# A change to a kernel

A Trainium2 kernel in raw Bass for eight cores. Each change is traced through the code before it is run; then its result is given, and at the end why.

## The inputs

From the reference program:

~~~python
D_MODEL = 1024
BATCH = 8
SEQ = 4096
DEPTH = 1
CHUNK = 64
D_MIX = D_MODEL
EPS = 1e-6
NEG_INF = -1e30
ATTN_WIDTH = D_MIX // 2
ATTN_HEAD_DIM = 64
ATTN_Q_HEADS = ATTN_WIDTH // ATTN_HEAD_DIM
ATTN_KV_HEADS = 2
ATTN_GROUP = ATTN_Q_HEADS // ATTN_KV_HEADS
WINDOW = 128
WINDOW_CHUNKS = WINDOW // CHUNK
ROPE_THETA = 10000.0
HGRN_WIDTH = D_MIX - ATTN_WIDTH
HGRN_EXPAND = 128
HGRN_HEADS = HGRN_WIDTH // HGRN_EXPAND
HGRN_KEY_DIM = HGRN_EXPAND
HGRN_VAL_DIM = HGRN_WIDTH // HGRN_HEADS
D_FF = 2816
FFN_RES_WEIGHT = 0.5
N_SUBLAYERS = 3
N_MOD = 3 * N_SUBLAYERS
PROJ_WIDTHS = (ATTN_WIDTH, ATTN_KV_HEADS * ATTN_HEAD_DIM, ATTN_KV_HEADS * ATTN_HEAD_DIM,
               HGRN_WIDTH, HGRN_WIDTH, HGRN_WIDTH, HGRN_WIDTH)
PROJ_OFFSETS = tuple(int(o) for o in np.cumsum(PROJ_WIDTHS)[:-1])
D_PROJ = int(sum(PROJ_WIDTHS))
kernel_name = "hybrid_swa_sink_hgrn2_macaron_block"
def setup_inputs(seed: int = 0) -> dict:
    key = jax.random.key(seed)
    ks = jax.random.split(key, 16)
    f32 = jnp.float32
    x = jax.random.normal(ks[0], (BATCH, SEQ, D_MODEL), f32)
    c = jax.random.normal(ks[1], (BATCH, D_MODEL), f32)
    offset = jax.random.randint(ks[2], (BATCH, 1), 0, 64, dtype=jnp.int32) * CHUNK
    positions = (offset + jnp.arange(SEQ, dtype=jnp.int32)[None, :]).astype(jnp.int32)
    w_cond = jax.random.normal(ks[3], (DEPTH, D_MODEL, N_MOD * D_MODEL), f32) * (0.5 * D_MODEL ** -0.5)
    b_cond = jax.random.normal(ks[4], (DEPTH, N_MOD * D_MODEL), f32) * 0.01
    norm_pre = 1.0 + 0.02 * jax.random.normal(ks[5], (DEPTH, N_SUBLAYERS, D_MODEL), f32)
    norm_post = 1.0 + 0.02 * jax.random.normal(ks[6], (DEPTH, N_SUBLAYERS, D_MODEL), f32)
    ffn_w_in = jax.random.normal(ks[7], (DEPTH, 2, D_MODEL, 2 * D_FF), f32) * (D_MODEL ** -0.5)
    ffn_w_out = jax.random.normal(ks[8], (DEPTH, 2, D_FF, D_MODEL), f32) * (D_FF ** -0.5)
    w_mix_in = jax.random.normal(ks[9], (DEPTH, D_MODEL, D_PROJ), f32) * (D_MODEL ** -0.5)
    w_mix_out = jax.random.normal(ks[10], (DEPTH, D_MIX, D_MODEL), f32) * (D_MIX ** -0.5)
    attn_sinks = jax.random.normal(ks[11], (DEPTH, ATTN_Q_HEADS), f32)
    hgrn_lb_logits = 1.0 + 0.1 * jax.random.normal(ks[12], (DEPTH + 1, HGRN_WIDTH), f32)
    hgrn_gnorm = 1.0 + 0.02 * jax.random.normal(ks[13], (DEPTH, HGRN_VAL_DIM), f32)
    return {"x": x, "c": c, "positions": positions, "w_cond": w_cond, "b_cond": b_cond,
            "norm_pre": norm_pre, "norm_post": norm_post, "ffn_w_in": ffn_w_in,
            "ffn_w_out": ffn_w_out, "w_mix_in": w_mix_in, "w_mix_out": w_mix_out,
            "attn_sinks": attn_sinks, "hgrn_lb_logits": hgrn_lb_logits, "hgrn_gnorm": hgrn_gnorm}
~~~

## The kernel

This version passes the check below. Parts that the changes do not touch are left out, as marked.

~~~python
import numpy as np
from contextlib import ExitStack
import ml_dtypes
import concourse.bass as bass
import concourse.mybir as mybir
from concourse.bass_utils import run_bass_kernel_spmd
F32 = mybir.dt.float32
BF16 = mybir.dt.bfloat16
I32 = mybir.dt.int32
AF = mybir.ActivationFunctionType
ALU = mybir.AluOpType
AX = mybir.AxisListType
S = 4096
D = 1024
DFF = 2816
NF = DFF // 128
TB = 512
# ... lines 18 to 30 left out
LAST = NJ - 1
MIX_LAG = 3
NBK = [len(blks) for _, blks in JOBS]
def mixer_of(j):
    m = j - MIX_LAG
# ... lines 36 to 48 stand in the diff
OI = {}
RI = {}
for _j in range(NJ):
    for _f, _i in SEQ[_j]:
        GI[_j, _f, _i] = len(GI) + 1
    for _n in range(2):
        for _i in range(NBK[_j]):
            for _t in range(4):
                OI[_j, _n, _i, _t] = len(OI) + 1
    for _i in range(NBK[_j]):
        for _t in range(4):
            RI[_j, _i, _t] = len(RI) + 1
CI = {}
for _j in range(NJ):
    for _n, _i, _c in STEPS[_j]:
        if _i == NBK[_j] - 1 and _c < 5 and not (_j == LAST and _n == 1):
            CI[_j, _n, _c] = len(CI) + 1
NORMS = [("F", 0, 0), ("F", 0, 1), ("F", 1, 0), ("F", 1, 1), ("F", 2, 0)]
for _j in range(2, LAST):
    if next_mixer(_j) is not None:
        NORMS.append(("M", next_mixer(_j)))
    NORMS.append(("F", _j + 1, 0))
NQ = {key: q for q, key in enumerate(NORMS)}
MODS = [1, 0, 2, 4, 3, 5, 7, 6, 8]
MI = {v: i for i, v in enumerate(MODS)}
# ... lines 74 to 101 left out
FSQ = {1: {47: 0, 48: 1, 50: 2, 51: 3}, 2: {47: 0, 48: 1, 53: 2, 54: 3}}
MIX_CASTS = {(1, 1): "F", (1, 5): "V", (1, 9): "G", (1, 13): "Q", (1, 17): "Y", (1, 20): "K", (1, 32): "O0", (3, 2): "O1"}
CASTS = {3: (5, 8, 11, 14, 17, 20), 4: (2, 6, 10, 13, 16, 19), 5: (2, 6, 10, 14, 18)}
WHEN = {}
for _at, _tab in (("pe", PE_AT), ("act", ACT_AT), ("dve", DVE_AT)):
# ... lines 107 to 112 stand in the diff
def exi(tile, kb):
    return 2 * tile + kb
class Land:
    def __init__(self, h):
        self.h = h
# ... lines 118 to 121 left out
def build():
# ... lines 123 to 148 left out
    with ExitStack() as es:
        V, A, G_, P, SP = nc.vector, nc.scalar, nc.gpsimd, nc.tensor, nc.sync
        def sem(name):
            return es.enter_context(nc.semaphore(name))
        s_gate, s_up, s_out, s_chunk = sem("gate"), sem("up"), sem("out_bank"), sem("out_chunk")
        s_tT, s_mod = sem("norm_transposed"), sem("mod_matmul")
        s_pf, s_pv, s_pg, s_py, s_qk = sem("proj_f"), sem("proj_v"), sem("proj_g"), sem("proj_y"), sem("proj_qk")
        s_qT, s_sc, s_at = sem("qk_transposed"), sem("scores"), sem("attn_pv")
        s_kT, s_ub, s_rs, s_oo = sem("k2_transposed"), sem("state_add"), sem("rec_scores"), sem("rec_out")
        s_cT, s_yo = sem("cat_transposed"), sem("mix_out")
        s_tanh, s_osq, s_xsq, s_hev = sem("gate_tanh"), sem("out_square"), sem("x_square"), sem("h_moved")
        s_ft, s_vc, s_gt, s_ln = sem("f_tanh"), sem("v_moved"), sem("g_tanh"), sem("log_f")
        s_vb, s_qc, s_ex = sem("attn_v_moved"), sem("qkT_moved"), sem("probs")
        s_yt, s_ee, s_xx, s_k2, s_sb = sem("y_tanh"), sem("exp_b"), sem("exp_minus_b"), sem("k2_moved"), sem("state_moved")
        s_sq, s_cc, s_ysq, s_misc_a = sem("rec_square"), sem("catT_moved"), sem("mix_square"), sem("act_setup")
        s_tg, s_act, s_ob, s_oeps, s_ores = sem("gate_silu"), sem("ffn_act"), sem("out_scaled"), sem("out_eps"), sem("out_res")
        s_xeps, s_xn, s_hev0 = sem("x_eps"), sem("x_normed"), sem("h0_moved")
        s_ff, s_gu, s_gs, s_scan = sem("forget"), sem("g_silu"), sem("g_scaled"), sem("log_cumsum")
        s_rope, s_den, s_cat = sem("rope"), sem("attn_den"), sem("attn_cat")
# ... lines 168 to 173 stand in the diff
        d_brow, d_npo, d_ropest = sem("ld_brow"), sem("ld_npo"), sem("st_rope")
        d_wf1 = sem("cast_wf1")
        d_wm = {g: sem("cast_wm" + g) for g in MG}
        d_fw = [Land(sem("fw%d" % i)) for i in range(6)]
        d_fp = [Land(sem("fp%d" % i)) for i in range(6)]
        d_wb = [Land(sem("wb%d" % i)) for i in range(6)]
        d_stg = [Land(sem("stg%d" % i)) for i in range(8)]
        d_xin = [Land(sem("xin%d" % i)) for i in range(2)]
        d_xre = [Land(sem("xre%d" % i)) for i in range(2)]
        d_xob = [Land(sem("xob%d" % i)) for i in range(2)]
        d_ob = [Land(sem("ob%d" % i)) for i in range(8)]
        d_om = [Land(sem("om%d" % i)) for i in range(4)]
        d_mw = [Land(sem("mw%d" % i)) for i in range(3)]
        d_mk, d_cs = Land(sem("mk")), Land(sem("cs"))
        ps = es.enter_context(nc.psum_tensor("psum_all", [128, 8 * 512], F32))
        ps16 = ps.bitcast(BF16)
        def bank(b, n=1):
            return ps[:, b * 512:(b + n) * 512]
        def bank16(b):
            return ps16[:, b * 1024:(b + 1) * 1024]
        X0, X1, Y0, Y1 = 4, 5, 6, 7
# ... lines 195 to 223 left out
        bcol = take("bcol", [128, 9, 8], F32)
        onesf = take("onesf", [128, 128], F32)
        a_col = take("a_col", [128, 3, 8], F32)
        sh_col = take("sh_col", [128, 3, 8], F32)
        Gt = take("G", [128, 3, D], BF16)
        fw = [take("fw%d" % i, [128, 2048], BF16) for i in range(5)]
        act0 = take("act", [128, NF, TB], BF16)
        hF = take("hF", [128, 8, TB], BF16)
# ... lines 232 to 238 left out
        R = pos[0]
# ... lines 240 to 278 left out
        stg = [at("stg%d" % i, [128, 2, D], F32, R + o) for i, o in enumerate(stg_off)]
        hF2 = at("hF2", [128, 8, TB], BF16, R + 36864)
        fw.append(at("fw5", [128, 2048], BF16, R + 45056))
        acc = at("acc", [128, D], F32, R + 49152)
        brow = at("brow", [128, D], F32, R + 53248)
        npo = at("npo", [128, D], F32, R + 57344)
        rc = at("rc", [128, NT, 32], F32, R + 61440)
        act1 = at("act2", [128, NF, TB], BF16, R + 65536)
        ob2_off = R + 88064
        for i in range(4):
            ob.append(at("obb%d" % i, [128, D], F32, ob2_off + 4096 * i))
# ... lines 290 to 298 left out
        hFs, acts = (hF, hF2), (act0, act1)
# ... lines 300 to 308 left out
        for v in MODS[2:]:
            for q in range(4):
                n = (MI[v] - 2) * 4 + q
                s_ = (3, 4, 5, 0)[n % 4]
                mod_land[v, q] = (stg[s_],) + d_stg[s_].next()
        p = 0
        for j in range(NJ):
# ... lines 316 to 327 left out
            elif j == MIX_END - 1:
# ... lines 329 to 332 left out
        def released(j, c):
            if c < NF:
                return s_up, GI[j, c, NBK[j] - 1]
            n, ci = divmod(c - NF, 6)
# ... lines 337 to 340 left out
        for q in range(len(NORMS)):
            for tt in range(4):
# ... lines 343 to 345 left out
                elif NORMS[q][0] == "F" and NORMS[q][1] >= 3 and tt >= 2:
# ... lines 347 to 359 left out
        for n, key in enumerate(order):
# ... lines 361 to 366 left out
            elif was[0] == "O":
# ... lines 368 to 396 left out
        def pe():
            modn = [0]
            hlast = [0]
            def norm_T(q, halves, banks):
                for d2, b in zip(halves, banks):
                    for tt in range(4):
                        P.wait_ge(s_xn, q * 4 + tt + 1)
                        for i in range(2):
                            mt = P.transpose(bank16(b)[:, i * 512 + tt * 128:i * 512 + (tt + 1) * 128],
                                             xn[tt][:, (2 * d2 + i) * 128:(2 * d2 + i + 1) * 128], ident[:])
                    mt.then_inc(s_tT, 1)
                hlast[0] = hev(q, 7 if q else 3)
            def mod_matmuls(v, banks):
                n = modn[0]
                if n >= 2:
                    P.wait_ge(s_modc, n)
                    P.wait_ge(s_hev, hlast[0])
                P.wait_ge(s_acc, 16 * (MI[v] + 1))
                if v % 3 != 2:
                    for c in range(8):
                        mt = P.matmul(bank(banks[0])[:, c:c + 1], lhsT=acc[:, c * 128:(c + 1) * 128], rhs=onesf[:, 0:1], start=True, stop=True)
                else:
                    for hf in range(2):
# ... lines 420 to 425 stand in the diff
            def gate(j, f, i, p):
                gi = GI[j, f, i]
                h = hFs[i]
                wt, land, value = FW[j, f]
                w3 = wt[:].rearrange("p (k c) -> p k c", c=256)
                P.wait_ge(land, value)
                b = 2 * (p % 2)
                if p >= 2:
                    P.wait_ge(s_tg, gi - 2)
# ... lines 435 to 447 stand in the diff
                mt.then_inc(s_gate, 1)
            def up(j, f, i, p):
                gi = GI[j, f, i]
                h = hFs[i]
                w3 = FW[j, f][0][:].rearrange("p (k c) -> p k c", c=256)
                b = 2 * (p % 2)
                if p >= 2:
                    P.wait_ge(s_act, gi - 2)
# ... lines 456 to 461 stand in the diff
            def out_free(j, n, i, tt):
                if n or i:
                    k = OI[j, 0, i - 1, tt] if n == 0 else OI[j, 1, i - 1, tt] if i else OI[j, 0, NBK[j] - 1, tt]
                    P.wait_ge(s_osq, k)
                    P.wait_ge(s_ob, k)
                else:
                    f, b = SEQ[j][-2 + tt // 2]
                    P.wait_ge(s_act if tt % 2 else s_tg, GI[j, f, b])
            def out_chunk(j, n, i, ci, half):
                f0, f1 = OUT_SPLIT[ci]
                wt, land, value = FW[j, NF + n * 6 + ci]
# ... lines 473 to 476 left out
                for tt in (2 * half, 2 * half + 1):
                    if ci == 0:
                        out_free(j, n, i, tt)
                    for f in range(f0, f1):
                        mt = P.matmul(bank(tt), lhsT=acts[i][:, f, tt * 128:(tt + 1) * 128], rhs=wt[:, (f - f0) * 512:(f - f0 + 1) * 512],
                                      start=(f == 0), stop=(f == NF - 1))
# ... lines 483 to 486 left out
            def out_tile(j, tt):
                out_free(j, 1, 0, tt)
                for ci, (f0, f1) in enumerate(OUT_SPLIT):
                    wt, land, value = FW[j, NF + 6 + ci]
                    P.wait_ge(land, value)
                    for f in range(f0, f1):
                        mt = P.matmul(bank(tt), lhsT=acts[0][:, f, tt * 128:(tt + 1) * 128], rhs=wt[:, (f - f0) * 512:(f - f0 + 1) * 512],
                                      start=(f == 0), stop=(f == NF - 1))
                mt.then_inc(s_out, 1)
            def feat(b, m, name, c, done):
# ... lines 497 to 500 left out
                mt.then_inc(done, 1)
            def tokn(b, m, name, tt, done):
# ... lines 503 to 506 left out
                mt.then_inc(done, 1)
            def qk_proj(m, tt):
# ... lines 509 to 512 left out
                for k in range(8):
                    P.matmul(bank(X0), lhsT=hM[:, k, tt * 128:(tt + 1) * 128], rhs=wq[:, k, :], start=(k == 0), stop=(k == 7))
# ... lines 515 to 517 left out
            def qk_T(T):
                P.wait_ge(s_rope, 6 * (T + 1))
                P.wait_ge(s_vb, T + 1)
                for k in range(5):
                    mt = P.transpose(bank16(X0)[:, k * 128:(k + 1) * 128], qkr[:, k * 128:(k + 1) * 128], ident[:])
                mt.then_inc(s_qT, 1)
            def scores(T):
                P.wait_ge(s_qc, T + 1)
                for kb, b in (((0, X0), (1, Y0)) if T else ((1, Y0),)):
# ... lines 527 to 537 left out
            def attn_pv(T):
                P.wait_ge(s_ex, exi(T, 1))
                kbs = (0, 1) if T else (1,)
                for hh in range(8):
                    g, k = hh // 4, hh % 4
                    for n, kb in enumerate(kbs):
                        mt = P.matmul(bank(X0 + g)[:, k * 65:(k + 1) * 65], lhsT=PTs[:, g, kb, k * 128:(k + 1) * 128],
                                      rhs=vbe[(T - 1 + kb) % 3][:, g, :], start=(n == 0), stop=(n == len(kbs) - 1))
                mt.then_inc(s_at, 1)
            def k2_T(C):
                P.wait_ge(s_k2t, C + 1)
                for t in range(4):
                    mt = P.transpose(bank16(Y1)[:, t * 128:(t + 1) * 128], k2T[:, t * 128:(t + 1) * 128], ident[:])
                mt.then_inc(s_kT, 1)
            def state_add(C):
# ... lines 553 to 556 left out
                for t in range(4):
                    for a in range(2):
                        mt = P.matmul(bank(X0 + a)[:, t * 128:(t + 1) * 128], lhsT=k2[a * 64:(a + 1) * 64, t, :],
# ... lines 560 to 581 left out
            def cat_T(T):
                tt = T % 4
                for k in range(8):
                    mt = P.transpose(bank16(Y1)[:, k * 128:(k + 1) * 128], cat[:, tt, k * 128:(k + 1) * 128], ident[:])
                mt.then_inc(s_cT, 1)
            def mix_out(T):
                P.wait_ge(s_cc, T + 1)
                for n, name in enumerate(("O0", "O1")):
                    wt, land, value = MW[T // 4, name]
                    P.wait_ge(land, value)
                    for k in range(8):
                        mt = P.matmul(bank(X0 + n), lhsT=catT[:, k, :], rhs=wt[:, k, :], start=(k == 0), stop=(k == 7))
                mt.then_inc(s_yo, 1)
            def behind(j, h):
                m, mn = mixer_of(j), next_mixer(j)
                if m is not None:
# ... lines 598 to 642 left out
                    if t is not None:
                        if t:
                            P.wait_ge(s_ym, T0 + t)
                        elif mn is not None:
                            P.wait_ge(s_hev, hev(NQ["M", mn], 7))
# ... lines 648 to 650 left out
                if mn is not None:
                    T0 = 4 * mn
                    t = WHEN.get(("pe", "F", h))
                    if t is not None:
                        if t:
                            P.wait_ge(s_ft, T0 + t)
                        else:
                            P.wait_ge(s_hev, hev(NQ["M", mn], 7))
                        feat(Y0, mn, "F", t, s_pf)
                kind, d2s = PE_NORM.get(h, (None, None))
                if kind == "M" and mn is not None:
                    q = NQ["M", mn]
                    if d2s[0] == 0:
                        if m is not None:
                            P.wait_ge(s_st, 8 * (4 * m + 4))
                        else:
                            mods_free()
                            P.wait_ge(s_hev, hlast[0])
                        norm_T(q, d2s, (X0, X1))
                    elif d2s[0] == 2:
# ... lines 671 to 673 left out
                    else:
                        P.wait_ge(s_hev, hev(q, 1))
                        norm_T(q, d2s, (X0,))
                elif kind == "F" and j < LAST:
                    q = NQ["F", j + 1, 0]
                    if d2s[0] == 0:
                        if j < MIX_LAG:
                            mods_free()
                        P.wait_ge(s_hev, hlast[0])
# ... lines 683 to 685 left out
                    elif d2s[0] == 1:
# ... lines 687 to 689 left out
                    else:
                        if m is not None:
                            P.wait_ge(s_ym, 4 * m + 4)
                        norm_T(q, d2s, (X0, X1))
                if mn is not None and h in PE_V:
                    tt = PE_V[h]
                    P.wait_ge(s_hev, hev(NQ["F", j + 1, 0], 2 * tt + 1))
                    tokn((Y1, Y0, X0, X1)[tt], mn, "V", tt, s_pv)
# ... lines 698 to 700 left out
                        P.wait_ge(s_vc, 4 * mn + tt + 1)
                    else:
                        P.wait_ge(s_gu, 4 * mn + tt - 1)
                    tokn((Y1, Y0)[tt % 2], mn, "G", tt, s_pg)
            P.wait_ge(d_ident, 16)
# ... lines 706 to 719 stand in the diff
                        if j == 0:
                            P.wait_ge(s_hev0, 4)
                        norm_T(q, (0, 1, 2, 3), (X0, X1, Y0, Y1))
                    if i == NBK[j] - 1:
                        behind(j, 2 * f + 1)
                        if (j, "g", f) in MOD_PE:
                            mod_matmuls(MOD_PE[j, "g", f], (X0, X1))
                for s, (n, i, ci) in enumerate(STEPS[j]):
                    if j == LAST and n == 1:
                        out_tile(j, ci)
                    elif NBK[j] == 1:
# ... lines 731 to 737 left out
                    if (j, "o", s) in MOD_PE:
                        mod_matmuls(MOD_PE[j, "o", s], (X0, X1))
        def actp():
            A.dma_start(out=ccol[:], in_=ccol_d).then_inc(d_ccol, 16)
            A.dma_start(out=ident[:], in_=ident_d).then_inc(d_ident, 16)
            A.dma_start(out=bcol[:], in_=bcol_d).then_inc(d_cols, 16)
            A.dma_start(out=npre[:], in_=npre_d).then_inc(d_cols, 16)
            A.wait_ge(d_ccol, 16)
            A.activation(out=ca[:], in_=ccol[:], func=AF.Tanh, scale=0.5).then_inc(s_misc_a, 1)
            def x_square(q, tt):
                t, land, value = XIN[q, tt]
                A.wait_ge(land, value)
                if q:
                    A.wait_ge(s_tT, 4 * q)
                A.activation(out=xn[tt][:], in_=t[:], func=AF.Square, accum_out=st[(4 * q + tt) % 8][:, 0:1]).then_inc(s_xsq, 1)
            def h_move(q, dcs, h, k):
                for dc in dcs:
                    d2, i = divmod(dc, 2)
                    b = NORM_BANK[NORMS[q][0] if q != 0 and not (NORMS[q][0] == "F" and NORMS[q][2] == 1) else "first"][d2]
                    A.wait_ge(s_tT, 4 * q + d2 + 1)
                    A.activation(out=h[:, dc, :], in_=bank16(b)[:, i * 512:(i + 1) * 512], func=AF.Identity,
                                 scale=a_col[:, k, dc:dc + 1], bias=sh_col[:, k, dc:dc + 1]).then_inc(s_hev, 1)
# ... lines 760 to 774 left out
            def before(j, h):
                m, mn = mixer_of(j), next_mixer(j)
                if m is not None:
# ... lines 778 to 802 left out
                    if t is not None:
                        T = T0 + t
                        A.wait_ge(s_qT, T + 1)
                        A.activation(out=qkT[T % 3][:], in_=bank16(X0)[:, 0:640], func=AF.Copy).then_inc(s_qc, 1)
                    t = WHEN.get(("act", "ex", h))
                    if t is not None:
                        T = T0 + t
                        for kb in ((0, 1) if T else (1,)):
                            A.wait_ge(s_sc, exi(T, kb))
                            parts = ((0, 128, 0, 64), (64, 128, 64, 128)) if kb == 0 else ((0, 64, 0, 64), (0, 128, 64, 128))
                            b = X0 if kb == 0 else Y0
# ... lines 814 to 826 left out
                    if t is not None:
                        A.wait_ge(s_kT, T0 + t + 1)
                        A.activation(out=k2[:], in_=bank16(Y1)[:, 0:512].rearrange("p (t d) -> p t d", d=128), func=AF.Copy).then_inc(s_k2, 1)
# ... lines 830 to 842 left out
                    if t is not None:
                        A.wait_ge(s_cT, T0 + t + 1)
                        A.activation(out=catT[:], in_=bank16(Y1).rearrange("p (j t) -> p j t", t=128), func=AF.Copy).then_inc(s_cc, 1)
                    t = WHEN.get(("act", "ysq", h))
                    if t is not None:
# ... lines 848 to 850 left out
                        A.activation(out=junk[:], in_=bank(X0, 2), func=AF.Square,
                                     accum_out=yst(T0 + t)[:, 0:1]).then_inc(s_ysq, 1)
                if mn is not None:
                    t = WHEN.get(("act", "ft", h))
                    if t is not None:
# ... lines 856 to 859 left out
                        elif C:
# ... lines 861 to 863 left out
                    if t is not None:
                        x_square(NQ["M", mn], t)
                kind, d0, d1 = ACT_H.get(h, (None, 0, 0))
                if kind == "M" and mn is not None:
                    h_move(NQ["M", mn], range(d0, d1), hM, 1)
                elif kind == "F" and j < LAST:
                    h_move(NQ["F", j + 1, 0], range(d0, d1), hF, 0 if JOBS[j + 1][0] == 0 else 2)
                if h in FSQ[NBK[j]] and j < LAST:
                    x_square(NQ["F", j + 1, 0], FSQ[NBK[j]][h])
                if j < LAST and NBK[j + 1] == 2 and h in (60, 62, 64):
                    x_square(NQ["F", j + 1, 1], (h - 60) // 2)
                if mn is not None:
                    if h in ACT_V:
                        tt = ACT_V[h]
                        A.wait_ge(s_pv, 4 * mn + tt + 1)
                        A.activation(out=vt[:, tt, :], in_=bank((Y1, Y0, X0, X1)[tt]), func=AF.Copy).then_inc(s_vc, 1)
# ... lines 880 to 886 left out
            def g_tanh(n):
# ... lines 888 to 891 left out
                elif n:
# ... lines 893 to 895 left out
            def setup(j, f):
# ... lines 897 to 900 left out
                    A.activation(out=esink[:], in_=esink[:], func=AF.Exp).then_inc(s_misc_a, 1)
                if j == 0 and f == 9:
                    A.wait_ge(s_rt, 18)
                    A.activation(out=kf[:], in_=rc[:], func=AF.Sin).then_inc(s_misc_a, 1)
# ... lines 905 to 914 stand in the diff
                        before(j, 2 * f)
# ... lines 916 to 922 stand in the diff
                        setup(j, f)
                for s, (n, i, ci) in enumerate(STEPS[j]):
                    if NBK[j] == 1:
                        before(j, 44 + 2 * s)
# ... lines 927 to 931 left out
                    elif ci == 5:
                        for tt in range(4):
                            out_square(j, n, i, tt)
        def dve():
            V.memset(negc[:], -SHIFT).then_inc(s_setup, 1)
            V.memset(mhalf[:], -0.5).then_inc(s_setup, 1)
            V.memset(onesf[:], 1.0).then_inc(s_setup, 1)
            V.wait_ge(s_misc_a, 1)
            V.scalar_tensor_tensor(out=ca[:], in0=ca[:], scalar=1.0, in1=ccol[:], op0=ALU.add, op1=ALU.mult).then_inc(s_setup, 1)
            V.wait_ge(s_setup, 4)
            V.tensor_scalar(out=ca[:], in0=ca[:], scalar1=0.5, scalar2=None, op0=ALU.mult).then_inc(s_setup, 1)
            def x_eps(q, tt):
                n = 4 * q + tt
                V.wait_ge(s_xsq, n + 1)
                t = st[n % 8]
                V.tensor_scalar(out=t[:, 1:2], in0=t[:, 0:1], scalar1=D * EPS, scalar2=None, op0=ALU.add).then_inc(s_xeps, 1)
            def x_norm(q, tt):
                n = 4 * q + tt
                V.wait_ge(s_xpw, n + 1)
                V.tensor_scalar(out=xn[tt][:], in0=XIN[q, tt][0][:], scalar1=st[n % 8][:, 1:2], scalar2=32.0,
# ... lines 952 to 963 stand in the diff
                        else:
                            V.wait_ge(s_acc, n - 1)
                            V.scalar_tensor_tensor(out=dst, in0=src, scalar=ca[:, kk:kk + 1], in1=dst, op0=ALU.mult, op1=ALU.add).then_inc(s_acc, 1)
            def mod_fin(v, banks):
                k = v // 3
                n = MI[v]
                V.wait_ge(s_mod, n + 1)
                if v % 3 == 1:
                    V.wait_ge(d_cols, 32)
                    V.scalar_tensor_tensor(out=a_col[:, k, :], in0=bank(banks[0])[:, 0:8], scalar=1.0, in1=bcol[:, v, :],
                                           op0=ALU.add, op1=ALU.add).then_inc(s_setup, 1)
                    colsum[0] += 1
                    V.wait_ge(s_setup, colsum[0])
                    V.tensor_tensor(out=a_col[:, k, :], in0=a_col[:, k, :], in1=npre[:, k, :], op=ALU.mult).then_inc(s_modc, 1)
                elif v % 3 == 0:
                    V.wait_ge(d_cols, 32)
                    V.tensor_tensor(out=sh_col[:, k, :], in0=bank(banks[0])[:, 0:8], in1=bcol[:, v, :], op=ALU.add).then_inc(s_modc, 1)
                else:
                    V.wait_ge(d_brow, 16 * (k + 1))
                    V.wait_ge(d_npo, 16 * (k + 1))
                    for hf in range(2):
                        c = slice(hf * 512, (hf + 1) * 512)
                        V.tensor_tensor(out=brow[:, c], in0=bank(banks[hf]), in1=brow[:, c], op=ALU.add).then_inc(s_setup, 1)
                    colsum[0] += 2
                    V.wait_ge(s_setup, colsum[0])
                    rw = (1.0 if k == 1 else 0.5) * 32.0
                    V.scalar_tensor_tensor(out=Gt[:, k, :], in0=brow[:], scalar=rw, in1=npo[:], op0=ALU.mult, op1=ALU.mult).then_inc(s_modc, 1)
            colsum = [5]
            def silu(j, f, i, p):
# ... lines 993 to 995 left out
                V.scalar_tensor_tensor(out=t[:], in0=t[:], scalar=1.0, in1=bank(2 * (p % 2)), op0=ALU.add, op1=ALU.mult).then_inc(s_tg, 1)
# ... lines 997 to 1002 left out
            def out_scale(j, n, i, tt):
# ... lines 1004 to 1011 left out
                if n == 1:
                    e = est[(RI[j, i, tt] - 1) % 8]
                    V.tensor_scalar(out=e[:, 2:3], in0=e[:, 0:1], scalar1=e[:, 1:2], scalar2=D * EPS, op0=ALU.add, op1=ALU.add).then_inc(s_oeps, 1)
            def out_res(j, i, tt):
# ... lines 1016 to 1021 left out
                if j < LAST:
                    V.scalar_tensor_tensor(out=o[:], in0=o[:], scalar=e[:, 2:3], in1=x[:], op0=ALU.mult, op1=ALU.add).then_inc(s_ores, 1)
                else:
                    for c in (slice(0, 512), slice(512, 1024)):
                        V.scalar_tensor_tensor(out=o[:, c], in0=o[:, c], scalar=e[:, 2:3], in1=x[:, c], op0=ALU.mult, op1=ALU.add).then_inc(s_ores, 1)
            def scan(C):
                c = C % 4
                V.wait_ge(s_ln, C // 4 + 1)
                V.tensor_tensor_scan(out=lb[:, c, :], data0=rmask[:], data1=lb[:, c, :], initial=0.0, op0=ALU.mult, op1=ALU.add).then_inc(s_scan, 1)
            def rope(T):
# ... lines 1032 to 1040 left out
                qk3 = bank(X0, 2)[:, 0:640].rearrange("p (h d) -> p h d", d=64)
# ... lines 1042 to 1051 left out
                V.tensor_tensor(out=o3[:, :, 32:64], in0=ra, in1=rb, op=ALU.add).then_inc(s_rope, 1)
            def attn_norm(T):
# ... lines 1054 to 1058 left out
                o4 = bank(X0, 2).rearrange("p (b c) -> p b c", c=512)[:, :, 0:260].rearrange("p b (h e) -> p b h e", e=65)
                V.tensor_tensor(out=d[:, 0, :].rearrange("p (b h) -> p b h", h=4), in0=o4[:, :, :, 64],
                                in1=esink[:].rearrange("p (b h) -> p b h", h=4), op=ALU.add).then_inc(s_den, 1)
# ... lines 1062 to 1067 left out
            def q_tilde(C):
                V.wait_ge(s_yt, C + 1)
                V.scalar_tensor_tensor(out=ta[:], in0=ta[:], scalar=1.0, in1=bank(Y0), op0=ALU.add, op1=ALU.mult).then_inc(s_q1, 1)
# ... lines 1071 to 1088 left out
            def state(C):
# ... lines 1090 to 1095 left out
                for n in range(8):
                    src = carry[:, c, :] if n == 0 else Sf[:, n - 1, :]
                    dst = carry[:, c, :] if n == 7 else Sf[:, n, :]
# ... lines 1099 to 1102 left out
                    V.scalar_tensor_tensor(out=dst, in0=src, scalar=dec[:, c, n:n + 1],
                                           in1=bank(X0 + n % 2)[:, (n // 2) * 128:(n // 2 + 1) * 128],
                                           op0=ALU.mult, op1=ALU.add).then_inc(s_st, 1)
# ... lines 1106 to 1109 left out
            def rec_sum(C):
                o = ost[C % 2]
                V.wait_ge(s_sq, C + 1)
                V.tensor_reduce(out=o[:, 0:4], in_=osq[:].rearrange("p (t e) -> p t e", e=128), axis=AX.X, op=ALU.add).then_inc(s_red, 1)
                V.wait_ge(s_red, C + 1)
                V.tensor_scalar(out=o[:, 4:8], in0=o[:, 0:4], scalar1=128 * EPS, scalar2=None, op0=ALU.add).then_inc(s_reps, 1)
# ... lines 1116 to 1124 left out
            def mix_scale(T):
# ... lines 1126 to 1128 left out
                V.tensor_tensor(out=om[T % 4], in0=bank(X0, 2), in1=Gt[:, 1, :], op=ALU.mult).then_inc(s_ym, 1)
                e = yst(T)
                V.tensor_scalar(out=e[:, 2:3], in0=e[:, 0:1], scalar1=D * EPS, scalar2=None, op0=ALU.add).then_inc(s_yeps, 1)
            def mix_res(T):
# ... lines 1133 to 1136 left out
                V.scalar_tensor_tensor(out=om[T % 4], in0=om[T % 4], scalar=yst(T)[:, 2:3], in1=x[:], op0=ALU.mult, op1=ALU.add).then_inc(s_yres, 1)
            def forget(C):
# ... lines 1139 to 1142 left out
                V.tensor_scalar(out=ff[:, c, :], in0=ta[:], scalar1=c01[:, 1, c:c + 1], scalar2=c01[:, 0, c:c + 1],
                                op0=ALU.mult, op1=ALU.add).then_inc(s_ff, 1)
            def g_gate(n):
                tt = n % 4
                V.wait_ge(s_gt, n + 1)
                V.scalar_tensor_tensor(out=gu[:], in0=gu[:], scalar=1.0, in1=bank((Y1, Y0)[tt % 2]), op0=ALU.add, op1=ALU.mult).then_inc(s_gu, 1)
# ... lines 1149 to 1153 left out
            def rope_tables(part):
                n = [(0, 6, 12)[part]]
                def done(mt):
# ... lines 1157 to 1166 left out
                if part == 0:
                    V.wait_ge(d_rope_in, 32)
                    done(V.tensor_copy(out=posf[:], in_=posi[:]))
                    done(V.tensor_tensor(out=ang[:], in0=posf[:].unsqueeze(2).broadcast_to([128, NT, 32]),
                                         in1=invf[:].unsqueeze(1).broadcast_to([128, NT, 32]), op=ALU.mult))
                    done(V.tensor_scalar(out=kf[:], in0=ang[:], scalar1=1.0 / TWO_PI, scalar2=None, op0=ALU.mult))
                    done(V.tensor_copy(out=ki[:], in_=kf[:]))
                    done(V.tensor_copy(out=kf[:], in_=ki[:]))
                    done(V.scalar_tensor_tensor(out=rr[:], in0=kf[:], scalar=-6.28125, in1=ang[:], op0=ALU.mult, op1=ALU.add))
                elif part == 1:
                    done(V.scalar_tensor_tensor(out=rr[:], in0=kf[:], scalar=-(TWO_PI - 6.28125), in1=rr[:], op0=ALU.mult, op1=ALU.add))
                    fold(rr, 0)
                else:
                    done(V.tensor_scalar(out=rc[:], in0=rr[:], scalar1=PI / 2, scalar2=None, op0=ALU.add))
                    fold(rc, 0)
            def mix_consts(part):
                if part == 0:
# ... lines 1184 to 1186 left out
                    V.tensor_scalar(out=esink[:], in0=sinks[:], scalar1=-SHIFT, scalar2=None, op0=ALU.add).then_inc(s_mc, 1)
                else:
                    V.wait_ge(s_misc_a, 2)
                    V.tensor_scalar(out=c01[:, 0, :], in0=lbt[:], scalar1=0.25, scalar2=0.75, op0=ALU.mult, op1=ALU.add).then_inc(s_mc, 1)
                    V.tensor_scalar(out=c01[:, 1, :], in0=lbt[:], scalar1=-0.25, scalar2=0.25, op0=ALU.mult, op1=ALU.add).then_inc(s_mc, 1)
            def before(j, h):
# ... lines 1193 to 1235 left out
                if mn is not None:
# ... lines 1237 to 1240 left out
                    if t is not None:
                        x_norm(NQ["M", mn], t)
                    t = WHEN.get(("dve", "xeps", h))
                    if t is not None:
                        x_eps(NQ["M", mn], t)
                if j < LAST:
                    q = NQ["F", j + 1, 0]
                    if h - 2 in FSQ[NBK[j]]:
                        x_norm(q, FSQ[NBK[j]][h - 2])
                    if h - 1 in FSQ[NBK[j]]:
                        x_eps(q, FSQ[NBK[j]][h - 1])
                    if NBK[j + 1] == 2:
                        q = NQ["F", j + 1, 1]
                        if h in (62, 64, 66):
                            x_norm(q, (h - 62) // 2)
                        if h in (60, 62, 64):
                            x_eps(q, (h - 60) // 2)
# ... lines 1258 to 1263 left out
            def setup(j, f):
                if j == 0:
                    if f == 1:
                        mix_consts(0)
                    elif f in (3, 4, 5):
                        rope_tables(f - 3)
                    elif f == 14:
                        mix_consts(1)
                mods(j, "g", f)
            def mods(j, ph, s):
                if (j, ph, s) in MOD_SUM:
# ... lines 1275 to 1277 left out
                    mod_sum(v, q, t)
                if (j, ph, s) in MOD_FIN:
                    mod_fin(MOD_FIN[j, ph, s], (X0, X1))
            def pre_o(j, k):
# ... lines 1282 to 1291 left out
                if j < LAST:
                    q = NQ["F", j + 1, 0]
                    if k in (1, 2, 4, 5):
                        x_norm(q, (0, 1, None, 2, 3)[k - 1])
                    if k in (0, 1, 3, 4):
                        x_eps(q, (0, 1, None, 2, 3)[k])
                    if NBK[j + 1] == 2:
                        q = NQ["F", j + 1, 1]
                        if k in (9, 10, 11):
                            x_norm(q, k - 9)
                        if k in (8, 9, 10, 11):
                            x_eps(q, k - 8)
# ... lines 1304 to 1306 left out
            for tt in range(4):
                x_eps(0, tt)
            V.wait_ge(d_stg[0].h, 16)
            V.wait_ge(s_setup, 5)
            mod_sum(1, 0, stg[0])
            for tt in range(4):
                x_norm(0, tt)
            for q in range(1, 4):
                V.wait_ge(d_stg[q].h, 16)
# ... lines 1316 to 1334 stand in the diff
                        before(j, 2 * f)
# ... lines 1336 to 1346 stand in the diff
                for s, (n, i, ci) in enumerate(STEPS[j]):
                    if NBK[j] == 1:
                        before(j, 44 + 2 * s)
                        before(j, 45 + 2 * s)
                    else:
# ... lines 1352 to 1355 left out
                    elif ci == 5:
# ... lines 1357 to 1359 left out
        def pool():
# ... lines 1361 to 1373 left out
                G_.tensor_tensor(out=t, in0=t, in1=mhalf[:, 0:4], op=ALU.pow).then_inc(s_rpw, 1)
            def mix_root(T):
                G_.wait_ge(s_yeps, T + 1)
                t = yst(T)[:, 2:3]
                G_.tensor_tensor(out=t, in0=t, in1=mhalf[:, 0:1], op=ALU.pow).then_inc(s_ypw, 1)
# ... lines 1379 to 1385 stand in the diff
                else:
                    free, value = released(0, c - 6)
                    G_.wait_ge(free, value)
                    G_.wait_ge(WB[c - 6][0], WB[c - 6][1])
                G_.dma_start(out=t[:, 0:width(c)], in_=wf_d[0, c, :, 0:width(c)]).then_inc(land, 16)
# ... lines 1391 to 1420 left out
            for j in range(NJ):
                m, mn = mixer_of(j), next_mixer(j)
                for p, (f, i) in enumerate(SEQ[j]):
# ... lines 1424 to 1437 left out
                if j == 2:
                    G_.wait_ge(s_up, GI[2, NF - 1, 0])
# ... lines 1440 to 1445 left out
                for s, (nn, i, ci) in enumerate(STEPS[j]):
# ... lines 1447 to 1453 left out
                    elif ci == 5 and nn == 1:
                        for tt in range(4):
                            out_root(j, i, tt)
                    if (j, NF + s) in MIX_CASTS:
# ... lines 1458 to 1461 left out
                        cast_mixer(MIX_CASTS[j, NF + s])
                    if NF + s in CASTS.get(j, ()):
                        free, value = released(j, NF + s)
                        G_.wait_ge(free, value)
                        cast_second()
                    if j == 0 and i == 1 and NF + 6 * nn + ci + 6 < NCHUNK:
                        cast(NF + 6 * nn + ci + 6)
        def sp():
            def load_x(q, tt):
# ... lines 1471 to 1483 left out
                elif XWAS[q, tt] is not None:
# ... lines 1485 to 1525 left out
            def load_mw(m, name):
# ... lines 1527 to 1532 left out
                elif name == "F":
                    SP.wait_ge(s_acc, 16 * 9)
                elif name in ("V", "G") and m:
                    SP.wait_ge(s_yo, 4 * m)
                elif name == "Q":
                    SP.wait_ge(s_pf, 4 * m + 4)
                elif name == "K" and m:
                    SP.wait_ge(s_qk, 4 * m)
                elif name == "Y":
                    SP.wait_ge(s_pv, 4 * m + 4)
                elif name == "O0":
                    SP.wait_ge(s_pg, 4 * m + 4)
                elif name == "O1":
                    SP.wait_ge(s_qk, 4 * m + 4)
                SP.dma_start(out=t[:].rearrange("p k c -> p (k c)"), in_=wm_s[MG[name], :, 0:n]).then_inc(land, 16)
            def load_mod(v, q):
                n = (MI[v] - 2) * 4 + q
                t, land, _ = mod_land[v, q]
# ... lines 1551 to 1558 stand in the diff
            loaded = [0]
            def mods(j, ph, s):
                if ph == "o" and s < 2:
                    ph, s = "g", s + NF
                if (j, ph, s - 2) in MOD_SUM and loaded[0] < len(pieces):
# ... lines 1564 to 1567 left out
            for k in range(8):
                SP.dma_start(out=stg[k][:], in_=wcond_d[(1, 0)[k // 4], :, 2 * (k % 4):2 * (k % 4) + 2, :]).then_inc(d_stg[k].h, 16)
# ... lines 1570 to 1575 left out
            for j in range(NJ):
                m, mn = mixer_of(j), next_mixer(j)
                for p, (f, i) in enumerate(SEQ[j]):
                    if p:
                        f_, i_ = SEQ[j][p - 1]
                        if i_ == NBK[j] - 1 and (j, f_) in FOLLOWS and FOLLOWS[j, f_][0]:
                            load_w(*FOLLOWS[j, f_])
                    elif j and (j - 1, NCHUNK - 1) in FOLLOWS:
# ... lines 1584 to 1625 left out
                    elif mn is not None and f == 20:
                        load_mw(mn, "F")
                for s, (n, i, ci) in enumerate(STEPS[j]):
                    k = s // NBK[j]
                    if s and not (j == LAST and n == 1):
                        n_, i_, ci_ = STEPS[j][s - 1]
                        was = (j, NF + 6 * n_ + ci_)
                    else:
                        i_, was = NBK[j] - 1, (j, NF - 1)
                    if i_ == NBK[j] - 1 and was in FOLLOWS and FOLLOWS[was][0] and not (j == LAST and n == 1):
                        load_w(*FOLLOWS[was])
                    if j == 0 and i == 0:
                        c = NF + 6 * n + ci
                        if NF < c < NCHUNK - 1:
# ... lines 1640 to 1655 left out
                    if mn is not None:
# ... lines 1657 to 1659 left out
                        elif k == 8:
                            load_mw(mn, "Q")
                        elif k == 11:
# ... lines 1663 to 1670 left out
            for tt in range(4):
                o, land, value, _ = OB[LAST, 0, tt]
                tile = JOBS[LAST][1][0] * 4 + tt
                for hf in range(2):
                    SP.wait_ge(s_ores, RI[LAST, 0, 0] - 1 + 2 * tt + hf + 1)
                    SP.dma_start(out=out_d[tile * 128:(tile + 1) * 128, hf * 512:(hf + 1) * 512], in_=o[:, hf * 512:(hf + 1) * 512]).then_inc(land, 16)
# ... lines 1677 to 1680 left out
        NORM_BANK = {"first": (X0, X1, Y0, Y1), "F": (Y1, Y0, X0, X1), "M": (X0, X1, Y0, X0)}
# ... lines 1682 to 1755 left out
~~~

## The check

Each version is built for the chip and then run in the instruction-level simulator with its race detector on. The run must end, and the outputs must be finite and agree with the reference within bounds. A version can fail by a data race, a semaphore race, a deadlock, NaN or inf, wrong values, a read of memory that it has not written, or a refusal by the build. The simulator fills memory that was never written with NaN and refuses most reads of bytes that still belong to an earlier tile. The race detector takes semaphore waits and drains, with what follows from them, as order. Queue order serves between TensorE's matmuls and transposes, except in the row-tile case below; on another engine it does not order a compute instruction's write after an earlier compute instruction's read, whatever the distance. It also counts as data races, when nothing orders them, two engines on one PSUM bank and 32-partition quadrant, reads included; two matmuls from different row tiles of one tiling mode into one bank and quadrant; and two Pool instructions in which different Q7 cores both read or both write the same 16 partitions, the cores being counted from each operand's start partition. A wait on an engine's compute instruction covers its earlier compute instructions. Most reads of SBUF or PSUM bytes last written under another tensor's name are refused, padding included.

## Change 1, to the kernel above

~~~diff
--- before.py
+++ after.py
@@ -36,13 +36,14 @@
     return m if 0 <= m < NB else None
 def next_mixer(j):
     return mixer_of(j + 1) if j + 1 < NJ else None
+LEAD = {0: 6, 1: 4}
 SEQ = []
 STEPS = []
 for _j in range(NJ):
     if NBK[_j] == 1:
         SEQ.append([(f, 0) for f in range(NF)])
     else:
-        SEQ.append([(f, i) for i in range(2) for f in range(3)] + [(f, i) for f in range(3, NF) for i in range(2)])
+        SEQ.append([(f, i) for i in range(2) for f in range(LEAD[_j])] + [(f, i) for f in range(LEAD[_j], NF) for i in range(2)])
     STEPS.append([(n, i, ci) for n in range(2) for i in range(NBK[_j]) for ci in range(6)])
 STEPS[LAST] = [(0, 0, ci) for ci in range(6)] + [(1, 0, tt) for tt in range(4)]
 GI = {}
@@ -107,6 +108,8 @@
     for _name, (_first, _dist) in _tab.items():
         for _t in range(4):
             WHEN[_at, _name, _first + _dist * _t] = _t
+SQ1 = {1: (0,), 2: (1, 2), 3: (3,)}
+H0 = {0: ("act", 1), 1: ("act", 2), 2: ("dve", 1), 3: ("dve", 2), 4: ("act", 3), 5: ("act", 4), 6: ("dve", 3), 7: ("dve", 4)}
 RES_AT = {1: (1, 7, 12, 18), 2: (1, 4, 6, 9, 11, 14, 16, 19)}
 def hev(q, dc):
     return dc + 1 if q == 0 else 4 + (q - 1) * 8 + dc + 1
@@ -168,6 +171,7 @@
         s_q1, s_qt, s_dec, s_kt, s_x2, s_k2t = sem("q_silu"), sem("q_tilde"), sem("decay"), sem("k_tilde"), sem("x_decay"), sem("k2")
         s_st, s_scm, s_red, s_reps, s_cat2 = sem("state"), sem("scores_masked"), sem("rec_sumsq"), sem("rec_eps"), sem("rec_cat")
         s_ym, s_yeps, s_yres = sem("mix_scaled"), sem("mix_eps"), sem("mix_res")
+        s_modh, s_sh0 = sem("mod_matmul_half"), sem("shift_half")
         s_acc, s_modc, s_setup, s_rt, s_mc = sem("mod_sum"), sem("mod_used"), sem("dve_setup"), sem("rope_table"), sem("mix_const")
         s_xpw, s_opw, s_rpw, s_ypw, s_zero = sem("x_root"), sem("out_root"), sem("rec_root"), sem("mix_root"), sem("zeroed")
         d_ccol, d_ident, d_cols, d_rope_in, d_mix_in = (sem("ld_ccol"), sem("ld_ident"), sem("ld_cols"), sem("ld_rope"), sem("ld_mix"))
@@ -420,6 +424,13 @@
                         mt = P.matmul(bank(banks[hf]), lhsT=onesf[:], rhs=acc[:, hf * 512:(hf + 1) * 512], start=True, stop=True)
                 mt.then_inc(s_mod, 1)
                 modn[0] += 1
+            def shift_matmuls(banks):
+                for hf in range(2):
+                    P.wait_ge(s_acc, 31 + hf)
+                    for c in range(4 * hf, 4 * hf + 4):
+                        mt = P.matmul(bank(banks[hf])[:, c:c + 1], lhsT=brow[:, c * 128:(c + 1) * 128], rhs=onesf[:, 0:1], start=True, stop=True)
+                    mt.then_inc((s_modh, s_mod)[hf], 1)
+                modn[0] += 1
             def mods_free():
                 if modn[0]:
                     P.wait_ge(s_modc, modn[0])
@@ -435,13 +446,13 @@
                 elif j:
                     P.wait_ge(s_osq, OI[j - 1, 1, NBK[j - 1] - 1, b])
                     P.wait_ge(s_ob, OI[j - 1, 1, NBK[j - 1] - 1, b])
-                else:
-                    P.wait_ge(s_modc, 2)
+                elif p == 0:
+                    P.wait_ge(s_modc, 1)
                 q = NQ["F", j, i]
                 for kk in range(8):
                     if f == 0:
-                        if q == 0 and kk >= 4:
-                            P.wait_ge(s_hev0, kk - 3)
+                        if q == 0:
+                            P.wait_ge(s_hev if H0[kk][0] == "act" else s_hev0, H0[kk][1])
                         else:
                             P.wait_ge(s_hev, hev(q, kk))
                     mt = P.matmul(bank(b), lhsT=w3[:, kk, 0:128], rhs=h[:, kk, :], start=(kk == 0), stop=(kk == 7))
@@ -456,6 +467,8 @@
                 elif j:
                     P.wait_ge(s_osq, OI[j - 1, 1, NBK[j - 1] - 1, b + 1])
                     P.wait_ge(s_ob, OI[j - 1, 1, NBK[j - 1] - 1, b + 1])
+                elif p == 0:
+                    P.wait_ge(s_modc, 2)
                 for kk in range(8):
                     mt = P.matmul(bank(b + 1), lhsT=w3[:, kk, 128:256], rhs=h[:, kk, :], start=(kk == 0), stop=(kk == 7))
                 mt.then_inc(s_up, 1)
@@ -706,14 +719,14 @@
             norm_T(0, (0, 1, 2, 3), (X0, X1, Y0, Y1))
             P.wait_ge(s_setup, 3)
             mod_matmuls(1, (0,))
-            mod_matmuls(0, (1,))
+            shift_matmuls((1, 3))
             for j in range(NJ):
                 for p, (f, i) in enumerate(SEQ[j]):
                     gate(j, f, i, p)
                     if i == NBK[j] - 1:
                         behind(j, 2 * f)
                     up(j, f, i, p)
-                    if NBK[j] == 2 and p == 2:
+                    if NBK[j] == 2 and p == LEAD[j] - 2:
                         q = NQ["F", j, 1]
                         mods_free()
                         P.wait_ge(s_hev, hlast[0])
@@ -905,10 +918,11 @@
                     A.activation(out=ang[:], in_=rr[:], func=AF.Sin).then_inc(s_misc_a, 1)
             for tt in range(4):
                 x_square(0, tt)
+            A.wait_ge(s_modc, 1)
+            A.wait_ge(s_sh0, 1)
+            h_move(0, (0, 1), hF, 0)
             A.wait_ge(s_modc, 2)
-            h_move(0, range(0, 4), hF, 0)
-            for tt in range(4):
-                x_square(1, tt)
+            h_move(0, (4, 5), hF, 0)
             for j in range(NJ):
                 for p, (f, i) in enumerate(SEQ[j]):
                     if i == 0:
@@ -916,7 +930,10 @@
                     gate_tanh(j, f, i, p)
                     if NBK[j] == 2 and j and p == 0:
                         x_square(NQ["F", j, 1], 3)
-                    if NBK[j] == 2 and p == 2:
+                    if j == 0:
+                        for tt in SQ1.get(p, ()):
+                            x_square(1, tt)
+                    if NBK[j] == 2 and p == LEAD[j] - 2:
                         h_move(NQ["F", j, 1], range(8), hF2, 0)
                     if i == NBK[j] - 1:
                         before(j, 2 * f + 1)
@@ -952,12 +969,12 @@
                                 op0=ALU.mult, op1=ALU.mult).then_inc(s_xn, 1)
             def mod_sum(v, q, t):
                 n0 = 16 * MI[v] + 4 * q
-                if q == 0 and MI[v]:
+                if q == 0 and MI[v] > 1:
                     V.wait_ge(s_mod, MI[v])
                 for k in range(2):
                     for hf in range(2):
                         n = n0 + 2 * k + hf
-                        dst, kk = acc[:, hf * 512:(hf + 1) * 512], 2 * q + k
+                        dst, kk = (acc if MI[v] != 1 else brow)[:, hf * 512:(hf + 1) * 512], 2 * q + k
                         src = t[:, k, hf * 512:(hf + 1) * 512]
                         if kk == 0:
                             V.tensor_scalar(out=dst, in0=src, scalar1=ca[:, 0:1], scalar2=None, op0=ALU.mult).then_inc(s_acc, 1)
@@ -1316,19 +1333,20 @@
                 mod_sum(1, q, stg[q])
             for q in range(4):
                 V.wait_ge(d_stg[4 + q].h, 16)
-                if q == 0:
+                mod_sum(0, q, stg[4 + q])
+                if q == 1:
                     mod_fin(1, (0,))
-                mod_sum(0, q, stg[4 + q])
-            mod_fin(0, (1,))
-            V.wait_ge(s_modc, 2)
-            for dc in range(4, 8):
-                V.wait_ge(s_tT, dc // 2 + 1)
-                V.tensor_scalar(out=hF[:, dc, :], in0=bank16(X0 + dc // 2)[:, dc % 2 * 512:dc % 2 * 512 + 512], scalar1=a_col[:, 0, dc:dc + 1], scalar2=sh_col[:, 0, dc:dc + 1],
-                                op0=ALU.mult, op1=ALU.add).then_inc(s_hev0, 1)
-            for tt in range(4):
-                x_eps(1, tt)
-            for tt in range(4):
-                x_norm(1, tt)
+            V.wait_ge(s_modc, 1)
+            V.wait_ge(d_cols, 32)
+            for hf, done, fin in ((0, s_modh, s_sh0), (1, s_mod, s_modc)):
+                V.wait_ge(done, hf + 1)
+                c = slice(4 * hf, 4 * hf + 4)
+                V.tensor_tensor(out=sh_col[:, 0, c], in0=bank((1, 3)[hf])[:, c], in1=bcol[:, 0, c], op=ALU.add).then_inc(fin, 1)
+                V.wait_ge(fin, hf + 1)
+                for dc in (4 * hf + 2, 4 * hf + 3):
+                    V.wait_ge(s_tT, dc // 2 + 1)
+                    V.tensor_scalar(out=hF[:, dc, :], in0=bank16(X0 + dc // 2)[:, dc % 2 * 512:dc % 2 * 512 + 512], scalar1=a_col[:, 0, dc:dc + 1],
+                                    scalar2=sh_col[:, 0, dc:dc + 1], op0=ALU.mult, op1=ALU.add).then_inc(s_hev0, 1)
             for j in range(NJ):
                 for p, (f, i) in enumerate(SEQ[j]):
                     if i == 0:
@@ -1336,11 +1354,17 @@
                     if NBK[j] == 2 and j and p == 1:
                         x_norm(NQ["F", j, 1], 3)
                     silu(j, f, i, p)
+                    if j == 0:
+                        for tt in SQ1.get(p - 1, ()):
+                            x_norm(1, tt)
                     if NBK[j] == 2 and j and p == 0:
                         x_eps(NQ["F", j, 1], 3)
                     if i == NBK[j] - 1:
                         before(j, 2 * f + 1)
                     ffn_act(j, f, i, p)
+                    if j == 0:
+                        for tt in SQ1.get(p, ()):
+                            x_eps(1, tt)
                     if i == NBK[j] - 1:
                         residuals(j, f)
                         setup(j, f)
@@ -1379,7 +1403,7 @@
             def cast(c):
                 t, land, _ = FW[0, c]
                 if c < 6:
-                    k = (5, 5, 6, 6, 7, 7)[c]
+                    k = (6, 7, 7, 7, 7, 7)[c]
                     G_.wait_ge(d_stg[k].h, 16)
                     if c == 5:
                         G_.wait_ge(s_acc, 16)
@@ -1551,8 +1575,7 @@
                 SP.wait_ge(s_acc, 32 if n < 4 else 16 * 2 + 4 * (n - 3))
                 SP.dma_start(out=t[:], in_=wcond_d[v, :, 2 * q:2 * q + 2, :]).then_inc(land, 16)
                 if q == 3 and v % 3 == 2:
-                    if v > 2:
-                        SP.wait_ge(s_modc, MI[v - 3] + 1)
+                    SP.wait_ge(s_modc, MI[v - 3] + 1 if v > 2 else 2)
                     SP.dma_start(out=brow[:], in_=brow_d[:, v // 3, :]).then_inc(d_brow, 16)
                     SP.dma_start(out=npo[:], in_=npost_d[:, v // 3, :]).then_inc(d_npo, 16)
             pieces = [(v, q) for v in MODS[2:] for q in range(4)]
~~~

### Trace

1. The hunks in order.
 - `LEAD = {0: 6, 1: 4}`: `SEQ` for the two-block jobs leads with 6 or 4 chunks of block 0 where it led with 3; `GI` and bank parity `p % 2` follow.
 - `SQ1` and `H0`: schedule tables for block 1's squares and for who moves each column of `hF`.
 - `s_modh`, `s_sh0`: new semaphores.
 - `shift_matmuls`: reads `brow`, writes banks 1 and 3.
 - `gate`/`up`: waits on `s_modc` 1 and 2 at p 0, and `H0` waits on `s_hev`/`s_hev0`.
 - PE preamble and `norm_T` for block 1, now at `p == LEAD[j] - 2`.
 - ACT: `h_move` of columns 0, 1 then 4, 5; block 1's squares go into the loop.
 - DVE: `mod_sum(0)` goes to `brow`; `mod_fin(1)` moves; shift halves and columns 2, 3, 6, 7; `x_eps`/`x_norm` of q 1 go into the loop.
 - Pool: `cast` waits on stg 6 and 7. SP: the `brow` load waits on `s_modc`.

2. Does `s_acc` 31 and 32 mean what `shift_matmuls` needs? `MI[1]` is 0 and `MI[0]` is 1, so `mod_sum(1)` gives increments 1 to 16 and `mod_sum(0)` 17 to 32. The last trip (q=3, k=1) has n=30 for half 0, taking the count to 31, and n=31 for half 1, taking it to 32. Each accumulating step waits on `n - 1`, which covers step n-2 on the same half. Matmuls c 0..3 read `brow` columns 0..511 after 31; c 4..7 read the rest after 32. Both counts fit.

3. The `s_mod` wait before `mod_sum(0)` is gone (`MI[v] > 1`). It kept `acc` from being overwritten while PE read it. The sum now goes to `brow`, so `acc` is next written by `mod_sum(2)`, which waits on `s_mod` 2. PE raises that on the last shift matmul, after `mod_matmuls(1)` on the same queue. That closes the reuse of `acc`.

4. `brow` is now written early. Its next writer is the DMA for v=2, behind `s_modc` 2. DVE raises that after waiting `s_mod` 2, which follows all eight shift matmuls, so the DMA cannot overtake the reads. Does `brow` (R+53248 to 57344) share bytes with a staging buffer still being read? `acc`, just below, cannot, since it is written from the first sum. Slots 3, 4, 5, 0 are reloaded while `brow` is live, so they should be elsewhere. Slots 6 and 7 have offsets in `stg_off`, a left-out line, so this place stays open and is not counted as a fault.

5. PSUM at the start. `mod_matmuls(1, (0,))` writes bank 0, the shift halves bank 1 columns 0..3 and bank 3 columns 4..7. Each column is a single `start=True` matmul; the Trainium skill's PSUM page states that `first_mm` clears bits and not data, so neighbours survive. DVE reads `bank((1, 3)[hf])[:, c]` with c 0:4 and 4:8, matching. It reads bank 1 while PE may write bank 3, never the same bank.

6. Gate at p 0 rewrites bank 0 after `s_modc` 1. That is raised by `mod_fin(1)`'s multiply, later on DVE than its read of bank 0. Up at p 0 rewrites bank 1 after `s_modc` 2, which covers both reads. Gate at p 1 uses bank 2, not touched before. Up at p 1 uses bank 3, behind the `s_modc` 2 that PE has already waited on. No PSUM conflict remains here.

7. Columns of `hF`. ACT raises `s_hev` 1, 2 for columns 0, 1 and 3, 4 for columns 4, 5. DVE raises `s_hev0` 1, 2 for columns 2, 3 and 3, 4 for columns 6, 7. `H0` has exactly these values. `hev(0, 3)` is still 4, so the q 1 count from 5 on is unchanged. ACT reads banks 4 and 6, DVE 5 and 7.

8. Are scale and bias ready? ACT waits `s_modc` 1 (all of `a_col`) and `s_sh0` 1 (`sh_col` 0..3), then `s_modc` 2 before columns 4, 5. DVE waits `fin` at 1 (`s_sh0`) and 2 (`s_modc`) before reading its own sums. `bcol` is behind `d_cols` 32. DVE's write of `sh_col` columns 4..7 is disjoint from what ACT reads in its first pair. All the new operands are ordinary SBUF/PSUM operands of DVE, PE and ACT.

9. Block 1's normalisation in the loop. ACT squares tt 0 at p 1, tt 1 and 2 at p 2, tt 3 at p 3, with `s_tT` 4 first, so the old `xn` transposes are finished. DVE runs `x_eps` at the same p after `ffn_act` and `x_norm` one p later after `silu`: p 2, p 3, p 4. The order is 0, 1, 2, 3, as counts `4 * q + tt + 1` need. PE transposes after up at p 4, waiting `s_xn` 8; DVE's `silu` at p 4 needs only that gate. ACT's `h_move` at p 4 comes after `gate_tanh` of p 4. No cycle among these three engines.

10. Does Pool close a cycle? The root for q 1 now needs `x_eps(1, 3)`, after `ffn_act` at p 3, hence casts 0..3. If Pool takes the q 1 roots before casts 0..3, it hangs. Pool's order between them is in left-out lines. The old stg 5, 6, 7 thresholds suggest early casts, but that is no proof. Casts 6 on wait on block 1's ups, so the q 1 roots must already come before them in the passing code. Casts 0..5 fill the six `fw` slots, and `LEAD` 6 uses exactly those.

11. A middle trip: p 6 is (0,1), whose up releases chunk 0 for cast 6; p 12 is (6,0), which needs cast 6. No seventh chunk is needed before a release. Job 1 leads with 4, below 6. The last two entries remain (21,0), (21,1), and 44 entries keep the parity, so `out_free` names the right banks. Job 1's norm stays at p 2, after `x_norm` tt 3 at p 1.

12. `norm_T` of q 1 overwrites banks 4..7 after `mods_free` (2), `s_hev` 4 and `s_hev0` 4, so all reads of q 0 are complete. The `cast` waits on stg 6 and 7 are met by one initial load each, as those slots are not in (3, 4, 5, 0). Cast 5 keeps its `s_acc` 16.

13. No printed line gives a race, miscount or cycle. The riskiest new access is `brow` as sum buffer, closed on the reuse side by SP's `s_modc` 2 wait; its overlap with stg 6 or 7, and Pool's root order, rest on unseen lines. The forecast is a pass, with deadlock or a race over `brow` as the residual risks.

Verdict before the run: it passes the check (chance of passing: 79 in 100).

### Result

The version passed the check. It also gave the right result on a Trainium2 chip.

## Why change 1 passed

A near version failed with a data race:

~~~text
PsumBankConflict: PSUM bank conflict (core 0): DVE READ(psum_all) and the earlier PE WRITE(psum_all) both use PSUM bank 1, partitions 0-31, and nothing orders them: the earlier instruction is PE instruction #48 and engine DVE is only synchronized with PE instructions through #44.
Prior Instruction I-248 :  PE Matmult out=[dt.float32@psum_all_set+519:[[4096, 128], [1, 1]]] in=[dt.float32@onesf_55_set:[[128, 128], [1, 1]], dt.float32@brow_150_set+896:[[1024, 128], [1, 128]]] start_tensor_calc=True stop_tensor_calc=True tile_size=(128, 128) tile_position=(0, 0)  update:S[mod_matmul]++1
[cut]
~~~

From that version to this one:

~~~diff
--- before.py
+++ after.py
@@ -425,9 +425,9 @@
                 mt.then_inc(s_mod, 1)
                 modn[0] += 1
-            def shift_matmuls(b):
+            def shift_matmuls(banks):
                 for hf in range(2):
                     P.wait_ge(s_acc, 31 + hf)
                     for c in range(4 * hf, 4 * hf + 4):
-                        mt = P.matmul(bank(b)[:, c:c + 1], lhsT=brow[:, c * 128:(c + 1) * 128], rhs=onesf[:, 0:1], start=True, stop=True)
+                        mt = P.matmul(bank(banks[hf])[:, c:c + 1], lhsT=brow[:, c * 128:(c + 1) * 128], rhs=onesf[:, 0:1], start=True, stop=True)
                     mt.then_inc((s_modh, s_mod)[hf], 1)
                 modn[0] += 1
@@ -720,5 +720,5 @@
             P.wait_ge(s_setup, 3)
             mod_matmuls(1, (0,))
-            shift_matmuls(1)
+            shift_matmuls((1, 3))
             for j in range(NJ):
                 for p, (f, i) in enumerate(SEQ[j]):
@@ -1342,5 +1342,5 @@
                 V.wait_ge(done, hf + 1)
                 c = slice(4 * hf, 4 * hf + 4)
-                V.tensor_tensor(out=sh_col[:, 0, c], in0=bank(1)[:, c], in1=bcol[:, 0, c], op=ALU.add).then_inc(fin, 1)
+                V.tensor_tensor(out=sh_col[:, 0, c], in0=bank((1, 3)[hf])[:, c], in1=bcol[:, 0, c], op=ALU.add).then_inc(fin, 1)
                 V.wait_ge(fin, hf + 1)
                 for dc in (4 * hf + 2, 4 * hf + 3):
~~~

The weakest place is the split shift. While DVE reads half 0 after `s_modh` 1, PE may still be running the matmuls for half 1, gated only by `s_acc` 32. Nothing orders that read against those writes, so they must not share a bank. `shift_matmuls((1, 3))` with `bank(banks[hf])`, and DVE's `bank((1, 3)[hf])[:, c]`, keep them in banks 1 and 3.

The near version put both halves in bank 1. Its message fits: offset 519 is 512 + 7, so column 7 of bank 1; `brow` offset 896 is 7 × 128, so c = 7; and the update `mod_matmul` is the end of half 1. DVE was ordered only through PE instruction #44, four before #48, likely c = 3, the one raising `s_modh`. The columns 0..3 and 7 are disjoint, yet the conflict stands.

The deciding rule is that two engines may not touch one PSUM bank and 32-partition quadrant unordered, whatever the columns. The message states it for the checker; the Trainium skill's PSUM page states it for the chip, as a real collision error. The reads are then covered by `P.wait_ge(s_modc, 2)` before up at p 0 rewrites bank 1; up at p 1 rewrites bank 3 later on the same queue.

The trace in hindsight. Step 5 decided it: half 0's read is in bank 1 and PE's concurrent writes are in bank 3, "never the same bank"; step 6 closes the later rewrites of banks 0, 1 and 3.

Two places rested on left-out lines: step 4, whether `brow` overlaps staging slots 6 or 7, and step 10, Pool's order of the q 1 roots against casts 0..3. The pass settles that neither gives a reported race or a hang in this version; the layout and the order themselves stay unprinted. Step 13 named `brow` as the riskiest new access, while the near version shows the bank split of step 5 was the tighter one.

To carry over. When one PSUM result is split so that a second engine reads the first part while TensorE still writes the second, check that the parts lie in different banks (or quadrants), since disjoint columns of one bank do not prevent the conflict.
